# A change to a kernel

A Trainium2 kernel in Tile for eight cores. Each change is traced through the code before it is run; then its result is given, and at the end why.

## The reference

~~~python
import jax, jax.numpy as jnp
from jax import lax
import numpy as np
D_MODEL = 2048
BATCH = 1
SEQ = 256
DEPTH = 1
D_MIX = D_MODEL
D_LRU = D_MIX // 2
D_RET = D_MIX - D_LRU
LRU_BLOCKS = 8
LRU_BLOCK_W = D_LRU // LRU_BLOCKS
CONV_W = 4
LRU_C = 8.0
RET_HEADS = 8
RET_HD = D_RET // RET_HEADS
CHUNK = 128
ROPE_BASE = 10000.0
D_FF = ((8 * D_MODEL + 3 * 256 - 1) // (3 * 256)) * 256
EPS = 1e-6
SPLITS = (D_LRU, 2 * D_LRU, 2 * D_LRU + D_RET, 2 * D_LRU + 2 * D_RET, 2 * D_LRU + 3 * D_RET)
D_IN = 2 * D_LRU + 4 * D_RET
kernel_name = "hymba_rglru_retention_hybrid"
def rmsnorm(x, w):
    xf = x.astype(jnp.float32)
    y = xf * lax.rsqrt(jnp.mean(xf * xf, axis=-1, keepdims=True) + EPS)
    return (y * w.astype(jnp.float32)).astype(x.dtype)
def causal_depthwise_conv(x, w, b):
    S = x.shape[1]
    xp = jnp.pad(x, ((0, 0), (CONV_W - 1, 0), (0, 0)))
    y = b
    for tap in range(CONV_W):
        y = y + xp[:, tap:tap + S, :] * w[tap]
    return y
def rg_lru(u, wa, ba, wx, bx, lam):
    B, S, _ = u.shape
    uf = u.astype(jnp.float32)
    ub = uf.reshape(B, S, LRU_BLOCKS, LRU_BLOCK_W)
    r = jax.nn.sigmoid(jnp.einsum('bsnc,ncd->bsnd', ub, wa.astype(jnp.float32)).reshape(B, S, D_LRU) + ba)
    i = jax.nn.sigmoid(jnp.einsum('bsnc,ncd->bsnd', ub, wx.astype(jnp.float32)).reshape(B, S, D_LRU) + bx)
    log_a = LRU_C * r * jax.nn.log_sigmoid(lam.astype(jnp.float32))
    a = jnp.exp(log_a)
    b = jnp.sqrt(-jnp.expm1(2.0 * log_a)) * (i * uf)
    def combine(left, right):
        a1, b1 = left
        a2, b2 = right
        return a1 * a2, a2 * b1 + b2
    _, h = lax.associative_scan(combine, (a, b), axis=1)
    return h.astype(u.dtype)
def rope(t, cos, sin):
    half = t.shape[-1] // 2
    t1, t2 = t[..., :half], t[..., half:]
    c = cos[None, :, None, :]
    s = sin[None, :, None, :]
    return jnp.concatenate([t1 * c - t2 * s, t1 * s + t2 * c], axis=-1)
def retention(q, k, v, g, gn_w):
    B, S, _ = q.shape
    H, Dh, C = RET_HEADS, RET_HD, CHUNK
    N = S // C
    f32 = jnp.float32
    pos = jnp.arange(S, dtype=f32)
    inv_freq = ROPE_BASE ** (-jnp.arange(0, Dh, 2, dtype=f32) / Dh)
    ang = pos[:, None] * inv_freq[None, :]
    cos, sin = jnp.cos(ang), jnp.sin(ang)
    qh = rope(q.astype(f32).reshape(B, S, H, Dh), cos, sin)
    kh = rope(k.astype(f32).reshape(B, S, H, Dh), cos, sin) * (Dh ** -0.5)
    vh = v.astype(f32).reshape(B, S, H, Dh)
    qc = qh.reshape(B, N, C, H, Dh)
    kc = kh.reshape(B, N, C, H, Dh)
    vc = vh.reshape(B, N, C, H, Dh)
    log_gamma = jnp.log1p(-jnp.exp2(-5.0 - jnp.arange(H, dtype=f32)))
    idx = jnp.arange(C)
    diff = idx[:, None] - idx[None, :]
    causal = diff >= 0
    decay = jnp.where(causal[None], jnp.exp(log_gamma[:, None, None] * jnp.where(causal, diff, 0)[None].astype(f32)), 0.0)
    scores = jnp.einsum('bnqhd,bnkhd->bnhqk', qc, kc) * decay[None, None]
    inner = jnp.einsum('bnhqk,bnkhe->bnqhe', scores, vc)
    zeta = jnp.exp(log_gamma[None, :] * (C - 1 - idx).astype(f32)[:, None])
    kv = jnp.einsum('bnkhd,bnkhe->bnhde', kc * zeta[:, :, None], vc)
    chunk_decay = jnp.exp(log_gamma * C)[:, None, None]
    def step(R, kv_n):
        return R * chunk_decay + kv_n, R
    _, R_prev = lax.scan(step, jnp.zeros((B, H, Dh, Dh), f32), jnp.moveaxis(kv, 1, 0))
    R_prev = jnp.moveaxis(R_prev, 0, 1)
    xi = jnp.exp(log_gamma[None, :] * (idx + 1).astype(f32)[:, None])
    cross = jnp.einsum('bnqhd,bnhde->bnqhe', qc * xi[:, :, None], R_prev)
    o = (inner + cross).reshape(B, S, H, Dh)
    mu = jnp.mean(o, axis=-1, keepdims=True)
    var = jnp.mean(jnp.square(o - mu), axis=-1, keepdims=True)
    on = ((o - mu) * lax.rsqrt(var + EPS)).reshape(B, S, D_RET) * gn_w.astype(f32)
    return (jax.nn.silu(g.astype(f32)) * on).astype(q.dtype)
def setup_float32(seed: int = 0) -> dict:
    key = jax.random.key(0)
    ks = jax.random.split(key, 20)
    f32 = jnp.float32
    def nrm(k, shape, scale):
        return jax.random.normal(k, shape, f32) * scale
    u = jax.random.uniform(ks[8], (DEPTH, D_LRU), f32, 0.9, 0.999)
    s = u ** (1.0 / LRU_C)
    lru_lambda = jnp.log(s) - jnp.log1p(-s)
    return {
        "x": nrm(ks[0], (BATCH, SEQ, D_MODEL), 1.0),
        "ln1_w": 1.0 + nrm(ks[1], (DEPTH, D_MODEL), 0.02),
        "w_in": nrm(ks[2], (DEPTH, D_MODEL, D_IN), D_MODEL ** -0.5),
        "conv_w": nrm(ks[3], (DEPTH, CONV_W, D_LRU), CONV_W ** -0.5),
        "conv_b": nrm(ks[4], (DEPTH, D_LRU), 0.01),
        "gate_a_w": nrm(ks[5], (DEPTH, LRU_BLOCKS, LRU_BLOCK_W, LRU_BLOCK_W), LRU_BLOCK_W ** -0.5),
        "gate_a_b": nrm(ks[6], (DEPTH, D_LRU), 0.01),
        "gate_x_w": nrm(ks[7], (DEPTH, LRU_BLOCKS, LRU_BLOCK_W, LRU_BLOCK_W), LRU_BLOCK_W ** -0.5),
        "gate_x_b": nrm(ks[9], (DEPTH, D_LRU), 0.01),
        "lru_lambda": lru_lambda,
        "ret_gn_w": 1.0 + nrm(ks[10], (DEPTH, D_RET), 0.02),
        "w_out": nrm(ks[11], (DEPTH, D_MIX, D_MODEL), D_MIX ** -0.5),
        "ln2_w": 1.0 + nrm(ks[12], (DEPTH, D_MODEL), 0.02),
        "w_ffn_gate": nrm(ks[13], (DEPTH, D_MODEL, D_FF), D_MODEL ** -0.5),
        "w_ffn_up": nrm(ks[14], (DEPTH, D_MODEL, D_FF), D_MODEL ** -0.5),
        "w_ffn_down": nrm(ks[15], (DEPTH, D_FF, D_MODEL), D_FF ** -0.5),
        "final_norm_w": 1.0 + nrm(ks[16], (D_MODEL,), 0.02),
    }
def reference_float32(x, ln1_w, w_in, conv_w, conv_b, gate_a_w, gate_a_b, gate_x_w, gate_x_b,
              lru_lambda, ret_gn_w, w_out, ln2_w, w_ffn_gate, w_ffn_up, w_ffn_down, final_norm_w):
    h = x
    for l in range(DEPTH):
        u = rmsnorm(h, ln1_w[l])
        proj = jnp.einsum('bsd,de->bse', u, w_in[l])
        lru_x, lru_g, q, k, v, ret_g = jnp.split(proj, SPLITS, axis=-1)
        lru_x = causal_depthwise_conv(lru_x, conv_w[l], conv_b[l])
        y_lru = rg_lru(lru_x, gate_a_w[l], gate_a_b[l], gate_x_w[l], gate_x_b[l], lru_lambda[l])
        y_lru = y_lru * jax.nn.gelu(lru_g)
        y_ret = retention(q, k, v, ret_g, ret_gn_w[l])
        y = jnp.concatenate([y_lru, y_ret], axis=-1)
        h = h + jnp.einsum('bse,ed->bsd', y, w_out[l])
        u = rmsnorm(h, ln2_w[l])
        ff = jax.nn.silu(jnp.einsum('bsd,df->bsf', u, w_ffn_gate[l])) * jnp.einsum('bsd,df->bsf', u, w_ffn_up[l])
        h = h + jnp.einsum('bsf,fd->bsd', ff, w_ffn_down[l])
    return rmsnorm(h, final_norm_w)
_drawn_inputs = setup_float32
def setup_float32(seed=0):
    import zlib
    import numpy as np
    out = dict(_drawn_inputs(seed))
    spreads = {}
    factors = {'ln1_w': 2.929,
     'conv_b': 9.048,
     'gate_a_b': 64.0,
     'gate_x_b': 64.0,
     'ret_gn_w': 6.952,
     'ln2_w': 4.275,
     'final_norm_w': 8.456}
    for name, (base, spread) in spreads.items():
        noise = np.random.default_rng([zlib.crc32(name.encode()), seed]).standard_normal(out[name].shape)
        drawn = base * np.exp(spread * noise) if base else spread * noise
        out[name] = __import__('jax').numpy.asarray(drawn.astype(out[name].dtype))
    for name, factor in factors.items():
        out[name] = (out[name] * factor).astype(out[name].dtype)
    return out
def setup_inputs():
    return {k: jnp.asarray(v).astype(jnp.bfloat16) for k, v in setup_float32(0).items()}
def reference(**inputs):
    out = reference_float32(**{k: v.astype(jnp.float32) for k, v in inputs.items()})
    return jax.tree.map(lambda v: v.astype(jnp.bfloat16), out)
~~~

## The kernel

This version passes the check below.

~~~python
from contextlib import ExitStack
import numpy as np
import concourse.bass as bass
from concourse import mybir
from concourse.libnrt import PhysicalAddress, get_dma_mask_from_physical, logical_to_physical_core_id
F32 = mybir.dt.float32
BF = mybir.dt.bfloat16
AF = mybir.ActivationFunctionType
OP = mybir.AluOpType
AX = mybir.AxisListType
G8 = [list(range(8))]
EPS = 1e-6
SYNC = mybir.DependencyInfo(mybir.DependencyClass.Sync, mybir.DependencyReason.DATA)
POOL = [mybir.EngineType.Pool]
LNEXP = "natural_log_exp_and_others"
def input_shard_spec():
    a = ("core_a", "core_b", "hbm")
    b = ("hbm", "core_a", "core_b")
    return {
        "x": (None, None, "hbm"),
        "ln1_w": (None, "hbm"),
        "w_in": (None, "hbm", None),
        "conv_w": (None, None, a),
        "conv_b": (None, a),
        "gate_a_w": (None, a, None, None),
        "gate_a_b": (None, a),
        "gate_x_w": (None, a, None, None),
        "gate_x_b": (None, a),
        "lru_lambda": (None, a),
        "ret_gn_w": (None, a),
        "w_out": (None, None, b),
        "ln2_w": (None, b),
        "w_ffn_gate": (None, None, a),
        "w_ffn_up": (None, None, a),
        "w_ffn_down": (None, None, b),
        "final_norm_w": (b,),
    }
def _tables():
    pos = np.arange(256, dtype=np.float64)
    inv = 10000.0 ** (-np.arange(0, 128, 2, dtype=np.float64) / 128)
    ang = inv[:, None] * pos[None, :]
    cos, sin = np.cos(ang), np.sin(ang)
    rope = np.stack([np.concatenate([cos, cos], 0), np.concatenate([sin, -sin], 0)], 1)
    lg = np.log1p(-np.exp2(-5.0 - np.arange(8, dtype=np.float64)))
    k = np.arange(128)[:, None]
    q = np.arange(256)[None, :]
    d = q - k
    m = np.where(d >= 0, np.exp(lg[:, None, None] * np.maximum(d, 0)[None]), 0.0) * 128 ** -0.5
    return rope.astype(np.float32), m.astype(np.float32)
def kernel(tc, ins, outs):
    nc = tc.nc
    out = outs[0]
    V, A, T, P, S = nc.vector, nc.scalar, nc.tensor, nc.gpsimd, nc.sync
    rope_np, mask_np = _tables()
    rope_d = nc.inline_tensor(rope_np, name="rope_tab")
    mask_d = nc.inline_tensor(mask_np, name="mask_tab")
    ident_d = nc.inline_tensor(np.eye(128, dtype=np.float32), name="identf")
    with (
        tc.sbuf_pool(name="c", bufs=1) as C,
        tc.tile_pool(name="w", bufs=2) as W,
        tc.tile_pool(name="ps", bufs=1, space=bass.MemoryType.PSUM) as PS,
        ExitStack() as ES,
    ):
        ES.enter_context(tc.manual_schedule())
        def load(dst, src, dep=None):
            d = S.dma_start(out=dst, in_=src)
            if dep is not None:
                tc.add_manual_dep(d.ins, dep.ins.name, SYNC, reason="load order")
            return d
        def mm(ps, lhsT, rhs, start, stop):
            T.matmul(ps, lhsT=lhsT, rhs=rhs, start=start, stop=stop, skip_group_check=True)
        xs = [C.tile([128, 1024], BF, name=f"x{t}") for t in range(2)]
        pid = S.partition_id()
        rows1 = C.tile([8, 128], BF, name="rows1")
        rows2 = C.tile([11, 128], BF, name="rows2")
        identf = C.tile([128, 128], F32, name="identf_s")
        A.dma_start(out=xs[0][:], in_=ins["x"][0, 0:128, :])
        A.dma_start(out=rows1[:], in_=ins["ln1_w"][0, :].rearrange("(r p) -> r p", p=128))
        A.dma_start(out=identf[:], in_=ident_d[:, :])
        A.dma_start(out=xs[1][:], in_=ins["x"][0, 128:256, :])
        A.preload_act_table_set(LNEXP)
        ba = A.partition_id() & 1
        wi = [C.tile([128, 8, 256], BF, name=f"wi{s}", tag="b4", bufs=6) for s in range(6)]
        ORDER = (0, 1, 5, 2, 3, 4)
        w_in = ins["w_in"][0].rearrange("(c p) n -> p c n", p=128)
        gw = C.tile([128, 2, 128], BF, name="gw")
        rope = C.tile([128, 2, 256], F32, name="rope")
        mask = C.tile([128, 256], F32, name="mask")
        pair = nc.s_assert_within(pid >> 1, 0, 3)
        def load_wi(s):
            load(wi[s][:], w_in[:, :, bass.ds(pair * 256 + 1024 * s, 256)])
        for q in ORDER[:3]:
            load_wi(q)
        xr = C.tile([128, 2, 256], BF, name="xr")
        wo = C.tile([128, 16, 256], BF, name="wo")
        wo_src = ins["w_out"][0].rearrange("(c p) n -> p c n", p=128)
        WI = [(wi[s][:], w_in[:, :, bass.ds(pair * 256 + 1024 * s, 256)]) for s in (2, 3, 4)]
        MASK = (mask[:], mask_d[bass.ds(pid, 1), :, :].rearrange("o p q -> (o p) q"))
        ROPE = (rope[:], rope_d[:, :, :])
        XR = (xr[:], ins["x"][0].rearrange("(t p) n -> p t n", p=128)[:, :, bass.ds(pair * 256, 256)])
        WO = [(wo[:, 8 * h:8 * h + 8, :], wo_src[:, 8 * h:8 * h + 8, :]) for h in range(2)]
        wf = C.tile([128, 16, 1408], BF, name="wf")
        dst_h = wf[:].rearrange("p (c h) n -> p h c n", h=2)
        sg = ins["w_ffn_gate"][0].rearrange("(c h p) n -> p h c n", p=128, h=2)
        su = ins["w_ffn_up"][0].rearrange("(c h p) n -> p h c n", p=128, h=2)
        PIECES = []
        for lo, w, off in ((0, 384, 0), (384, 320, 768)):
            for h in range(2):
                for q in range(2):
                    k = slice(4 * q, 4 * q + 4)
                    PIECES.append((dst_h[:, h, k, off:off + w], sg[:, h, k, lo:lo + w]))
                    PIECES.append((dst_h[:, h, k, off + w:off + 2 * w], su[:, h, k, lo:lo + w]))
        yL = C.tile([128, 8, 256], BF, name="yL")
        yR = C.tile([128, 8, 256], BF, name="yR")
        hH = [C.tile([128, 8, 256], BF, name=f"hH{i}") for i in range(2)]
        s2a = C.tile([128, 8, 2], F32, name="s2a")
        fA = [C.tile([128 if t < 5 else 64, 8, 256], BF, name=f"fA{t}") for t in range(6)]
        oA = [C.tile([128, 8, 256], BF, name=f"oA{t}") for t in range(2)]
        oS = [C.tile([128, 8, 1], F32, name=f"oS{t}") for t in range(2)]
        land = [C.tile([128, 260 if i == 0 else 256], BF, name=f"land{i}") for i in range(6)]
        shared = [yL[:], yR[:], hH[0][:], hH[1][:], s2a[:], *(f[:] for f in fA), oA[0][:], oA[1][:], *(x[:] for x in land), oS[0][:], oS[1][:]]
        L0 = 13
        cc = ES.enter_context(tc.collective(replica_groups=G8, shared_outs=shared, sems=len(shared)))
        P.dma_start(out=rows2[0:4, :], in_=ins["conv_w"][0, :, :])
        for i, n in enumerate(("conv_b", "gate_a_b", "gate_x_b", "lru_lambda", "ret_gn_w")):
            P.dma_start(out=rows2[4 + i:5 + i, :], in_=ins[n][:, :])
        P.dma_start(out=rows2[9:11, :], in_=ins["ln2_w"][0, :].rearrange("(r p) -> r p", p=128))
        P.dma_start(out=gw[:, 0, :], in_=ins["gate_a_w"][0, 0])
        P.dma_start(out=gw[:, 1, :], in_=ins["gate_x_w"][0, 0])
        def send(k, src, dst):
            inc = cc.remote_dma_broadcast_einops(dst, src, remote_sem=cc.sems[k], repeat="R p f -> S p R f")
            cc.wait_inc(cc.sems[k], inc, acquire=[dst])
        def send_pair(i, src):
            for arm in tc.SwitchCoreId(POOL, n=128):
                me, to = (logical_to_physical_core_id(q) for q in (arm.logical, arm.logical ^ 1))
                pa, m = PhysicalAddress.from_phys(to), get_dma_mask_from_physical(me, to)
                cc.remote_dma(land[i][:], src, remote_sem=cc.sems[L0 + i], pid=pa.pnc, routing_id=pa.rid, dma_engine_mask=m)
                cc.wait_inc(cc.sems[L0 + i], m.bit_count(), acquire=[land[i][:]])
        wz = C.tile([128, 256], BF, name="wz")
        V.memset(wz[:], 0.0)
        ones = C.tile([128, 128], BF, name="ones")
        V.memset(ones[:], 1.0)
        eps = C.tile([128, 2], F32, name="eps")
        V.memset(eps[:, 0:1], EPS)
        V.memset(eps[:, 1:2], 1e-37)
        xp = C.tile([128, 259], BF, name="xp")
        V.memset(xp[:, 0:3], 0.0)
        def warm(n):
            ps = PS.tile([128, 256], F32, name="warm", tag="sm", bufs=2)
            for _ in range(n):
                T.matmul(ps[:], lhsT=wz[:, 0:128], rhs=wz[:], start=True, stop=True)
        bv = V.partition_id() & 1
        warm(12)
        identb = C.tile([128, 128], BF, name="identb_s")
        V.tensor_copy(identb[:], identf[:])
        def to_cols(rows, n, name):
            ps = PS.tile([128, n], BF, name=name + "p", tag="sm", bufs=2)
            T.transpose(ps[:], rows[:], identb[0:n, 0:n])
            c = C.tile([128, n], F32, name=name)
            V.tensor_copy(c[:], ps[:])
            return c
        def rs_col(dst, ss):
            n = ss.shape[1]
            t = W.tile([128, 2], F32, name="rst", tag="rst", bufs=2)
            A.activation(t[:, 0:n], ss, AF.Ln, scale=1.0 / 2048, bias=eps[:, 0:1])
            A.activation(dst, t[:, 0:n], AF.Exp, scale=-0.5)
        def bc_tok(col2, name):
            ps = PS.tile([128, 256], F32, name=name + "p", tag="sm", bufs=2)
            for t in range(2):
                T.matmul(ps[:, 128 * t:128 * t + 128], lhsT=col2[:, t:t + 1].broadcast_to([128, 128]), rhs=identf[:], start=True, stop=True)
            sb = C.tile([128, 256], F32, name=name)
            A.copy(sb[:], ps[:])
            return sb
        ln1 = to_cols(rows1, 8, "ln1")
        snd = [C.tile([128, 260 if i == 0 else 256], BF, name=f"snd{i}") for i in range(6)]
        ss = snd[0][:, 256:260].bitcast(F32)
        xT = C.tile([128, 8, 256], BF, name="xT")
        junk = W.tile([128, 1024], BF, name="junk", bufs=1)
        def transposes(t, g):
            tp = PS.tile([128, 4, 128], BF, name="tp", tag="mm" if t else "tp", bufs=4 if t else 2)
            for i in range(4):
                c = 4 * g + i
                T.transpose(tp[:, i, :], xs[t][:, 128 * c:128 * c + 128], identb[:])
            return tp
        tps = {(0, g): transposes(0, g) for g in range(2)}
        warm(2)
        tps.update({(1, g): transposes(1, g) for g in range(2)})
        A.activation(junk[:], xs[0][:], AF.Square, accum_out=ss[:, 0:1])
        for t, g in ((0, 0), (1, 0), (1, 1)):
            V.tensor_tensor(xT[:, 4 * g:4 * g + 4, 128 * t:128 * t + 128], tps[t, g][:],
                            ln1[:, 4 * g:4 * g + 4].unsqueeze(2).broadcast_to([128, 4, 128]), OP.mult)
        for i in range(4):
            A.activation(xT[:, 4 + i, 0:128], tps[0, 1][:, i, :], AF.Copy, scale=ln1[:, 4 + i:5 + i])
        A.activation(junk[:], xs[1][:], AF.Square, accum_out=ss[:, 1:2])
        warm(2)
        l1 = C.tile([128, 8], F32, name="l1")
        def full(name, n=256, dt=F32):
            return C.tile([128, n], dt, name=name)
        sec = {}
        BEHIND = [WI[0:1], WI[1:2], [WI[2], MASK], [ROPE, WO[0]], [XR, WO[1]], PIECES[0:2]]
        def part(i, mid=None):
            s = ORDER[i]
            ps = PS.tile([128, 2, 256], F32, name=f"pj{s}", tag="mm", bufs=4)
            res = None
            for j in range(2):
                for c in range(8):
                    if (j, c) == (1, 4) and mid is not None:
                        res = mid()
                    if s == 4:
                        mm(ps[:, j, :], xT[:, c, 128 * j:128 * j + 128], wi[s][:, c, :], j == 0 and c == 0, False)
                    else:
                        mm(ps[:, j, :], wi[s][:, c, 128 * j:128 * j + 128], xT[:, c, :], j == 0 and c == 0, False)
            if s == 4:
                e = A.copy(snd[i][:].rearrange("p (t f) -> p t f", t=2), ps[:, :, bass.ds((1 - ba) * 128, 128)])
            else:
                e = A.copy(snd[i][:, 0:256], ps[:, bass.ds(1 - ba, 1), :].rearrange("p a f -> p (a f)"))
            send_pair(i, snd[i][:])
            sec[i] = ps
            for p in BEHIND[i]:
                load(*p, dep=e)
            return res
        def add(i):
            ps = sec[i]
            if ORDER[i] == 4:
                r = land[i][:].rearrange("p (t f) -> p t f", t=2).unsqueeze(2).broadcast_to([128, 2, 2, 128])
                mm(ps[:].rearrange("p t (h f) -> p t h f", h=2), identb[:], r, False, True)
                return ps
            mm(ps[:], identb[:], land[i][:, 0:256].unsqueeze(1).broadcast_to([128, 2, 256]), False, True)
            return ps[:, bass.ds(bv, 1), :].rearrange("p a f -> p (a f)")
        part(0)
        part(1)
        sst = C.tile([128, 2], F32, name="sst")
        V.tensor_tensor(sst[:], ss, land[0][:, 256:260].bitcast(F32), OP.add)
        rs1 = C.tile([128, 2], F32, name="rs1")
        rs_col(rs1[:], sst[:])
        cols = to_cols(rows2, 11, "cols")
        lam = cols[:, 7:8]
        A.activation(l1[:, 0:1], lam, AF.Abs)
        A.activation(l1[:, 1:2], l1[:, 0:1], AF.Exp, scale=-1.0)
        A.activation(l1[:, 2:3], l1[:, 1:2], AF.Ln, bias=1.0)
        A.preload_act_table(AF.Tanh)
        dw = C.tile([128, 4, 128], BF, name="dw")
        for k in range(4):
            V.tensor_scalar(dw[:, k, :], identb[:], cols[:, k:k + 1], None, OP.mult)
        hb = C.tile([128, 3], F32, name="hb")
        V.tensor_scalar(hb[:, 0:2], cols[:, 5:7], 0.5, None, OP.mult)
        V.tensor_scalar(hb[:, 2:3], cols[:, 8:9], 0.5, None, OP.mult)
        maskr, mask1 = full("maskr"), full("mask1", 128)
        rsq = C.tile([128, 2], F32, name="rsq")
        V.tensor_tensor(rsq[:], rs1[:], rs1[:], OP.mult)
        def mid2():
            return bc_tok(rs1, "rb1"), add(0), add(1)
        rb1, p0, p1 = part(2, mid2)
        V.tensor_tensor(xp[:, 3:259], p0, rb1[:], OP.mult)
        P.tensor_tensor(maskr[:], mask[:], rb1[:], OP.mult)
        P.tensor_tensor(mask1[:], mask[:, 0:128], rb1[:, 128:256], OP.mult)
        V.scalar_tensor_tensor(l1[:, 3:4], lam, 0.0, l1[:, 2:3], OP.min, OP.subtract)
        V.tensor_scalar(l1[:, 4:5], l1[:, 3:4], 4.0, None, OP.mult)
        V.tensor_scalar(l1[:, 5:6], l1[:, 3:4], -4.0, None, OP.mult)
        hc, nhc = l1[:, 4:5], l1[:, 5:6]
        up = PS.tile([128, 256], F32, name="up", tag="sm", bufs=2)
        for k in range(4):
            mm(up[:], dw[:, k, :], xp[:, k:k + 256], k == 0, k == 3)
        u = full("u", dt=BF)
        A.activation(u[:], up[:], AF.Identity, bias=cols[:, 4:5])
        g1, g2 = full("g1"), full("g2")
        V.tensor_tensor(g1[:], p1, rb1[:], OP.mult)
        A.activation(g2[:], g1[:], AF.Square)
        V.scalar_tensor_tensor(g2[:], g2[:], 1.0 / 0.044715, g1[:], OP.add, OP.mult)
        gps = PS.tile([128, 2, 256], F32, name="gps", tag="mm", bufs=4)
        def mid3():
            for j in range(2):
                mm(gps[:, j, :], gw[:, j, :], u[:], True, True)
            return add(2)
        p2 = part(3, mid3)
        th = C.tile([128, 2, 256], F32, name="th")
        for j in range(2):
            A.activation(th[:, j, :], gps[:, j, :], AF.Tanh, bias=hb[:, j:j + 1], scale=0.5)
        r1, r2 = full("r1"), full("r2")
        V.tensor_tensor(r1[:], p2, rb1[:], OP.mult)
        a_t, tz, a2 = full("a_t"), full("tz"), full("a2")
        A.activation(a_t[:], th[:, 0, :], AF.Exp, bias=hc, scale=hc)
        A.activation(tz[:], th[:, 0, :], AF.Tanh, bias=nhc, scale=nhc)
        A.activation(a2[:], a_t[:], AF.Square)
        A.activation(r2[:], r1[:], AF.Tanh, scale=0.5)
        A.activation(g2[:], g2[:], AF.Tanh, scale=0.044715 * 0.7978845608028654)
        iu, m = full("iu"), full("m")
        V.scalar_tensor_tensor(iu[:], th[:, 1, :], 1.0, u[:], OP.add, OP.mult)
        V.scalar_tensor_tensor(m[:], a2[:], 1.0, tz[:], OP.add, OP.mult)
        rot = {}
        def rotate(i, p):
            s = ORDER[i]
            t1 = W.tile([128, 256], F32, name="t1")
            t2 = W.tile([128, 256], F32, name="t2")
            ps = sec[i]
            V.tensor_tensor(t1[:], p, rope[:, 0, :], OP.mult)
            V.tensor_tensor(t2[0:64, :], ps[64:128, bass.ds(bv, 1), :].rearrange("p a f -> p (a f)"), rope[64:128, 1, :], OP.mult)
            V.tensor_tensor(t2[64:128, :], ps[0:64, bass.ds(bv, 1), :].rearrange("p a f -> p (a f)"), rope[0:64, 1, :], OP.mult)
            rot[s] = full(f"rot{s}", dt=BF)
            V.tensor_tensor(rot[s][:], t1[:], t2[:], OP.add)
        q3 = part(4, lambda: add(3))
        A.preload_act_table_set(LNEXP)
        A.activation(m[:], m[:], AF.Ln, bias=eps[:, 1:2])
        A.activation(m[:], m[:], AF.Exp, scale=0.5)
        rotate(3, q3)
        V.scalar_tensor_tensor(r1[:], r2[:], 1.0, r1[:], OP.add, OP.mult)
        V.scalar_tensor_tensor(g1[:], g2[:], 1.0, g1[:], OP.add, OP.mult)
        k4 = part(5, lambda: add(4))
        warm(6)
        rotate(4, k4)
        V.tensor_tensor(iu[:], iu[:], m[:], OP.mult)
        hs = full("hs")
        V.tensor_tensor_scan(hs[:], a_t[:], iu[:], 0.0, OP.mult, OP.add)
        sp = PS.tile([128, 512], F32, name="sp", tag="mm", bufs=4)
        vc = C.tile([128, 2, 128], BF, name="vc")
        vf = C.tile([128, 2, 128], F32, name="vf")
        vm = C.tile([128, 2], F32, name="vm")
        sd0 = full("sd0", dt=BF)
        sd1 = full("sd1", 128, BF)
        pv = add(5)
        mm(sp[:, 0:256], rot[3][:, 0:128], rot[2][:], True, True)
        mm(sp[:, 256:384], rot[3][:, 128:256], rot[2][:, 128:256], True, True)
        warm(6)
        V.scalar_tensor_tensor(sd0[:], sp[:, 0:256], rsq[:, 0:1], maskr[:], OP.mult, OP.mult)
        V.scalar_tensor_tensor(sd1[:], sp[:, 256:384], rsq[:, 1:2], mask1[:], OP.mult, OP.mult)
        for t in range(2):
            A.activation(vf[:, t, :], pv[:, t, bass.ds(ba * 128, 128)], AF.Copy, accum_out=vm[:, t:t + 1])
            V.tensor_scalar(vm[:, t:t + 1], vm[:, t:t + 1], -1.0 / 128, None, OP.mult)
            V.tensor_scalar(vc[:, t, :], vf[:, t, :], vm[:, t:t + 1], None, OP.add)
        yl = full("yl", dt=BF)
        yl_done = V.scalar_tensor_tensor(yl[:], hs[:], 0.25, g1[:], OP.mult, OP.mult)
        send(0, yl[:], yL[:])
        for p in PIECES[2:4]:
            load(*p, dep=yl_done)
        op = PS.tile([128, 256], F32, name="op", tag="mm", bufs=4)
        mm(op[:], vc[:, 0, :], sd0[:], True, False)
        mm(op[:, 128:256], vc[:, 1, :], sd1[:], False, True)
        sq = full("sq", dt=BF)
        A.activation(sq[:], op[:], AF.Square)
        vp = PS.tile([128, 256], F32, name="vp", tag="sm", bufs=2)
        T.matmul(vp[:], lhsT=ones[:], rhs=sq[:], start=True, stop=True)
        og = full("og")
        V.scalar_tensor_tensor(og[:], op[:], hb[:, 2:3], r1[:], OP.mult, OP.mult)
        sd = full("sd")
        A.activation(sd[:], vp[:], AF.Ln, scale=1.0 / 128, bias=eps[:, 0:1])
        A.activation(sd[:], sd[:], AF.Exp, scale=-0.5)
        yr = full("yr", dt=BF)
        yr_done = V.tensor_tensor(yr[:], sd[:], og[:], OP.mult)
        send(1, yr[:], yR[:])
        for p in PIECES[4:6]:
            load(*p, dep=yr_done)
        hw = [full(f"hw{i}", dt=BF) for i in range(2)]
        hb_ = [full(f"hbf{i}", dt=BF) for i in range(2)]
        hq = [full(f"hq{i}", dt=BF) for i in range(2)]
        hps = []
        for i in range(2):
            ps = PS.tile([128, 256], F32, name=f"hp{i}", tag="mm", bufs=4)
            hps.append(ps)
            for t in range(2):
                mm(ps[:, 128 * t:128 * t + 128], xr[:, t, 128 * i:128 * i + 128], identb[:], t == 0, False)
            for c in range(8):
                mm(ps[:], wo[:, c, 128 * i:128 * i + 128], yL[:, c, :], False, False)
        warm(4)
        for i in range(2):
            ps = hps[i]
            for c in range(8):
                mm(ps[:], wo[:, 8 + c, 128 * i:128 * i + 128], yR[:, c, :], False, c == 7)
            h_done = V.tensor_scalar(hw[i][:], ps[:], cols[:, 9 + i:10 + i], None, OP.mult)
            send(2 + i, hw[i][:], hH[i][:])
            A.activation(hq[i][:], ps[:], AF.Square)
        sps = PS.tile([128, 2], F32, name="sps", tag="sm", bufs=2)
        for t in range(2):
            for i in range(2):
                mm(sps[:, t:t + 1], hq[i][:, 128 * t:128 * t + 128], ones[:, 0:1], i == 0, i == 1)
        s2 = C.tile([128, 2], F32, name="s2")
        V.tensor_copy(s2[:], sps[:])
        send(4, s2[:], s2a[:])
        for i in range(2):
            A.copy(hb_[i][:], hps[i][:])
        fw = full("fw", dt=BF)
        for n, p in enumerate(PIECES[6:]):
            load(*p, dep=h_done if n == 0 else None)
        wd = [C.tile([128, 8, 256], BF, name=f"wd{t}", tag="b4", bufs=6) for t in range(6)]
        dsrc = ins["w_ffn_down"][0].rearrange("(r q) n -> q r n", r=8)
        for t in range(5):
            load(wd[t][:], dsrc[128 * t:128 * t + 128])
        load(wd[5][0:64], dsrc[640:704])
        load(fw[:], ins["final_norm_w"][:].rearrange("(o n) -> o n", o=1).broadcast_to([128, 256]))
        warm(10)
        pss = {}
        COL = {"G0": 0, "G1": 128, "G2": 256, "U0": 384, "U1": 512, "U2": 640,
               "G3": 768, "G4": 896, "M": 1024, "U3": 1152, "U4": 1280}
        def ffmm(names, h):
            if names not in pss:
                pss[names] = PS.tile([128, 2, 256], F32, name="fp" + names[0], tag="mm", bufs=4)
            ps = pss[names]
            for c in range(8):
                kt = 2 * (4 * (c & 1) + (c >> 1)) + h
                for j, n in enumerate(names):
                    mm(ps[:, j, :], wf[:, kt, COL[n]:COL[n] + 128], hH[h][:, c, :],
                       h == 0 and c == 0 and j == 0, h == 1 and c == 7 and j == len(names) - 1)
        def ffev(t, gate, ups):
            n = gate.shape[0]
            gt = W.tile([128, 256], F32, name="gt", bufs=2)
            ut = W.tile([128, 256], F32, name="ut", bufs=2)
            st = W.tile([128, 256], F32, name="st", bufs=2)
            ff = W.tile([128, 256], BF, name="ff", bufs=6)
            V.tensor_tensor(gt[0:n, :], gate, rb2[0:n, :], OP.mult)
            A.activation(st[0:n, :], gt[0:n, :], AF.Silu)
            lo = 0
            for src, p0 in ups:
                k = src.shape[0]
                V.tensor_tensor(ut[lo:lo + k, :], src, rb2[p0:p0 + k, :], OP.mult)
                lo += k
            V.tensor_tensor(ff[0:n, :], ut[0:n, :], st[0:n, :], OP.mult)
            send(5 + t, ff[0:n, :], fA[t][:])
        A3 = [("G0", "U0"), ("G1", "U1"), ("G2", "U2")]
        for names in A3:
            ffmm(names, 0)
        s2t = C.tile([128, 2], F32, name="s2t")
        V.tensor_reduce(s2t[:], s2a[:].rearrange("p r t -> p t r"), AX.X, OP.add)
        rs2 = C.tile([128, 2], F32, name="rs2")
        rs_col(rs2[:], s2t[:])
        rb2 = bc_tok(rs2, "rb2")
        A.preload_act_table(AF.Silu)
        for t, names in enumerate(A3):
            ffmm(names, 1)
            ffev(t, pss[names][:, 0, :], [(pss[names][:, 1, :], 0)])
        mx, p3, p4 = ("M",), ("G3", "U3"), ("G4", "U4")
        for names in (mx, p3, p4):
            for h in range(2):
                ffmm(names, h)
            if names == p3:
                ffev(3, pss[p3][:, 0, :], [(pss[mx][64:128, 0, :], 64), (pss[p3][0:64, 1, :], 0)])
        ffev(4, pss[p4][:, 0, :], [(pss[p3][64:128, 1, :], 64), (pss[p4][0:64, 1, :], 0)])
        ffev(5, pss[mx][0:64, 0, :], [(pss[p4][64:128, 1, :], 64)])
        A.preload_act_table_set(LNEXP)
        for t in range(2):
            dp = PS.tile([128, 256], F32, name=f"dp{t}", tag="mm", bufs=4)
            for i in range(2):
                mm(dp[:, 128 * i:128 * i + 128], hb_[i][:, 128 * t:128 * t + 128], identb[:], i == 0, False)
            for f in range(6):
                n = 128 if f < 5 else 64
                for r in range(8):
                    mm(dp[:], fA[f][0:n, r, 128 * t:128 * t + 128], wd[f][0:n, r, :], False, f == 5 and r == 7)
            oc = C.tile([128, 256], BF, name=f"oc{t}")
            os_ = C.tile([128, 1], F32, name=f"os{t}")
            j2 = W.tile([128, 256], F32, name="j2", bufs=1)
            V.tensor_tensor(oc[:], dp[:], fw[:], OP.mult)
            send(11 + t, oc[:], oA[t][:])
            A.activation(j2[:], dp[:], AF.Square, accum_out=os_[:])
            send(L0 + 6 + t, os_[:], oS[t][:])
            st3 = C.tile([128, 1], F32, name=f"st3{t}")
            V.tensor_reduce(st3[:], oS[t][:].rearrange("p r t -> p t r"), AX.X, OP.add)
            rs3 = C.tile([128, 1], F32, name=f"rs3{t}")
            rs_col(rs3[:], st3[:])
            of = C.tile([128, 2, 4, 256], BF, name=f"of{t}", tag="b4", bufs=6)
            src = oA[t][:].rearrange("p (q b) f -> p b q f", b=2)
            dst = out[0, 128 * t:128 * t + 128, :].rearrange("p (b q f) -> p b q f", b=2, q=4)
            def store(eng, b, q):
                eng.dma_start(out=dst[:, b, q:q + 2, :], in_=of[:, b, q:q + 2, :])
            A.activation(of[:, 1, 2:4, :], src[:, 1, 2:4, :], AF.Copy, scale=rs3[:])
            for b, q in ((0, 0), (0, 2), (1, 0)):
                V.tensor_scalar(of[:, b, q:q + 2, :], src[:, b, q:q + 2, :], rs3[:], None, OP.mult)
            store(S, 0, 0)
            store(S, 0, 2)
            store(A, 1, 2)
            store(A, 1, 0)
~~~

## The check

Each version is built for the chip and then run in the instruction-level simulator with its race detector on. The run must end, and the outputs must be finite and agree with the reference within bounds. A version can fail by a data race, a semaphore race, a deadlock, NaN or inf, wrong values, a read of memory that it has not written, or a refusal by the build. The simulator fills memory that was never written with NaN and refuses most reads of bytes that still belong to an earlier tile. Tile gives a tile its slot at its first write; tiles of one tag take their slots in the order in which the code first writes them, while other ready work may be reordered; a deadlock over slots is found when the kernel is built.

## Change 1, to the kernel above

~~~diff
--- before.py
+++ after.py
@@ -114,11 +114,10 @@
         yR = C.tile([128, 8, 256], BF, name="yR")
         hH = [C.tile([128, 8, 256], BF, name=f"hH{i}") for i in range(2)]
         s2a = C.tile([128, 8, 2], F32, name="s2a")
-        fA = [C.tile([128 if t < 5 else 64, 8, 256], BF, name=f"fA{t}") for t in range(6)]
-        oA = [C.tile([128, 8, 256], BF, name=f"oA{t}") for t in range(2)]
-        oS = [C.tile([128, 8, 1], F32, name=f"oS{t}") for t in range(2)]
-        land = [C.tile([128, 260 if i == 0 else 256], BF, name=f"land{i}") for i in range(6)]
-        shared = [yL[:], yR[:], hH[0][:], hH[1][:], s2a[:], *(f[:] for f in fA), oA[0][:], oA[1][:], *(x[:] for x in land), oS[0][:], oS[1][:]]
+        fA = [C.tile([128, 8 if t < 5 else 4, 256], BF, name=f"fA{t}") for t in range(6)]
+        oA = [C.tile([128, 8, 129], F32, name=f"oA{t}") for t in range(2)]
+        land = [C.tile([128, 130], F32, name="land0"), *(C.tile([128, 256], BF, name=f"land{i}") for i in range(1, 6))]
+        shared = [yL[:], yR[:], hH[0][:], hH[1][:], s2a[:], *(f[:] for f in fA), oA[0][:], oA[1][:], *(x[:] for x in land)]
         L0 = 13
         cc = ES.enter_context(tc.collective(replica_groups=G8, shared_outs=shared, sems=len(shared)))
         P.dma_start(out=rows2[0:4, :], in_=ins["conv_w"][0, :, :])
@@ -127,8 +126,8 @@
         P.dma_start(out=rows2[9:11, :], in_=ins["ln2_w"][0, :].rearrange("(r p) -> r p", p=128))
         P.dma_start(out=gw[:, 0, :], in_=ins["gate_a_w"][0, 0])
         P.dma_start(out=gw[:, 1, :], in_=ins["gate_x_w"][0, 0])
-        def send(k, src, dst):
-            inc = cc.remote_dma_broadcast_einops(dst, src, remote_sem=cc.sems[k], repeat="R p f -> S p R f")
+        def send(k, src, dst, pat="R p f -> S p R f", **sizes):
+            inc = cc.remote_dma_broadcast_einops(dst, src, remote_sem=cc.sems[k], repeat=pat, **sizes)
             cc.wait_inc(cc.sems[k], inc, acquire=[dst])
         def send_pair(i, src):
             for arm in tc.SwitchCoreId(POOL, n=128):
@@ -136,6 +135,16 @@
                 pa, m = PhysicalAddress.from_phys(to), get_dma_mask_from_physical(me, to)
                 cc.remote_dma(land[i][:], src, remote_sem=cc.sems[L0 + i], pid=pa.pnc, routing_id=pa.rid, dma_engine_mask=m)
                 cc.wait_inc(cc.sems[L0 + i], m.bit_count(), acquire=[land[i][:]])
+        def send_root(k, src, dst):
+            for arm in tc.SwitchCoreId(POOL, n=128):
+                r = arm.logical % 8
+                ids = [logical_to_physical_core_id(arm.logical - r + q) for q in range(8)]
+                m = [get_dma_mask_from_physical(q, ids[0]) for q in ids]
+                if r:
+                    pa = PhysicalAddress.from_phys(ids[0])
+                    cc.remote_dma(dst[:, r, :], src, remote_sem=cc.sems[k], pid=pa.pnc, routing_id=pa.rid, dma_engine_mask=m[r])
+                else:
+                    cc.wait_inc(cc.sems[k], sum(q.bit_count() for q in m[1:]), acquire=[dst])
         wz = C.tile([128, 256], BF, name="wz")
         V.memset(wz[:], 0.0)
         ones = C.tile([128, 128], BF, name="ones")
@@ -172,8 +181,10 @@
             A.copy(sb[:], ps[:])
             return sb
         ln1 = to_cols(rows1, 8, "ln1")
-        snd = [C.tile([128, 260 if i == 0 else 256], BF, name=f"snd{i}") for i in range(6)]
-        ss = snd[0][:, 256:260].bitcast(F32)
+        snd = [C.tile([128, 130], F32, name="snd0"), *(C.tile([128, 256], BF, name=f"snd{i}") for i in range(1, 6))]
+        ss = snd[0][:, 128:130]
+        def bf(tiles, i):
+            return tiles[i][:, 0:128].bitcast(BF) if i == 0 else tiles[i][:]
         xT = C.tile([128, 8, 256], BF, name="xT")
         junk = W.tile([128, 1024], BF, name="junk", bufs=1)
         def transposes(t, g):
@@ -197,7 +208,7 @@
         def full(name, n=256, dt=F32):
             return C.tile([128, n], dt, name=name)
         sec = {}
-        BEHIND = [WI[0:1], WI[1:2], [WI[2], MASK], [ROPE, WO[0]], [XR, WO[1]], PIECES[0:2]]
+        BEHIND = [WI[0:1], [WI[1], PIECES[0]], [WI[2], MASK, PIECES[1]], [ROPE, WO[0]], [XR, WO[1]], PIECES[2:4]]
         def part(i, mid=None):
             s = ORDER[i]
             ps = PS.tile([128, 2, 256], F32, name=f"pj{s}", tag="mm", bufs=4)
@@ -211,9 +222,9 @@
                     else:
                         mm(ps[:, j, :], wi[s][:, c, 128 * j:128 * j + 128], xT[:, c, :], j == 0 and c == 0, False)
             if s == 4:
-                e = A.copy(snd[i][:].rearrange("p (t f) -> p t f", t=2), ps[:, :, bass.ds((1 - ba) * 128, 128)])
+                e = A.copy(bf(snd, i).rearrange("p (t f) -> p t f", t=2), ps[:, :, bass.ds((1 - ba) * 128, 128)])
             else:
-                e = A.copy(snd[i][:, 0:256], ps[:, bass.ds(1 - ba, 1), :].rearrange("p a f -> p (a f)"))
+                e = A.copy(bf(snd, i), ps[:, bass.ds(1 - ba, 1), :].rearrange("p a f -> p (a f)"))
             send_pair(i, snd[i][:])
             sec[i] = ps
             for p in BEHIND[i]:
@@ -222,15 +233,15 @@
         def add(i):
             ps = sec[i]
             if ORDER[i] == 4:
-                r = land[i][:].rearrange("p (t f) -> p t f", t=2).unsqueeze(2).broadcast_to([128, 2, 2, 128])
-                mm(ps[:].rearrange("p t (h f) -> p t h f", h=2), identb[:], r, False, True)
+                mm(ps[:, :, bass.ds(bt * 128, 128)], identb[:], bf(land, i).rearrange("p (t f) -> p t f", t=2), False, True)
                 return ps
-            mm(ps[:], identb[:], land[i][:, 0:256].unsqueeze(1).broadcast_to([128, 2, 256]), False, True)
+            mm(ps[:, bass.ds(bt, 1), :].rearrange("p a f -> p (a f)"), identb[:], bf(land, i), False, True)
             return ps[:, bass.ds(bv, 1), :].rearrange("p a f -> p (a f)")
         part(0)
         part(1)
+        bt = T.partition_id() & 1
         sst = C.tile([128, 2], F32, name="sst")
-        V.tensor_tensor(sst[:], ss, land[0][:, 256:260].bitcast(F32), OP.add)
+        V.tensor_tensor(sst[:], ss, land[0][:, 128:130], OP.add)
         rs1 = C.tile([128, 2], F32, name="rs1")
         rs_col(rs1[:], sst[:])
         cols = to_cols(rows2, 11, "cols")
@@ -244,7 +255,7 @@
             V.tensor_scalar(dw[:, k, :], identb[:], cols[:, k:k + 1], None, OP.mult)
         hb = C.tile([128, 3], F32, name="hb")
         V.tensor_scalar(hb[:, 0:2], cols[:, 5:7], 0.5, None, OP.mult)
-        V.tensor_scalar(hb[:, 2:3], cols[:, 8:9], 0.5, None, OP.mult)
+        V.tensor_scalar(hb[:, 2:3], cols[:, 8:9], -0.5 / 128, None, OP.mult)
         maskr, mask1 = full("maskr"), full("mask1", 128)
         rsq = C.tile([128, 2], F32, name="rsq")
         V.tensor_tensor(rsq[:], rs1[:], rs1[:], OP.mult)
@@ -303,38 +314,36 @@
         A.activation(m[:], m[:], AF.Ln, bias=eps[:, 1:2])
         A.activation(m[:], m[:], AF.Exp, scale=0.5)
         rotate(3, q3)
-        V.scalar_tensor_tensor(r1[:], r2[:], 1.0, r1[:], OP.add, OP.mult)
-        V.scalar_tensor_tensor(g1[:], g2[:], 1.0, g1[:], OP.add, OP.mult)
         k4 = part(5, lambda: add(4))
         warm(6)
+        P.tensor_tensor(iu[:], iu[:], m[:], OP.mult)
         rotate(4, k4)
-        V.tensor_tensor(iu[:], iu[:], m[:], OP.mult)
-        hs = full("hs")
-        V.tensor_tensor_scan(hs[:], a_t[:], iu[:], 0.0, OP.mult, OP.add)
         sp = PS.tile([128, 512], F32, name="sp", tag="mm", bufs=4)
         vc = C.tile([128, 2, 128], BF, name="vc")
-        vf = C.tile([128, 2, 128], F32, name="vf")
-        vm = C.tile([128, 2], F32, name="vm")
+        vs = C.tile([128, 2], F32, name="vs")
         sd0 = full("sd0", dt=BF)
         sd1 = full("sd1", 128, BF)
         pv = add(5)
         mm(sp[:, 0:256], rot[3][:, 0:128], rot[2][:], True, True)
         mm(sp[:, 256:384], rot[3][:, 128:256], rot[2][:, 128:256], True, True)
-        warm(6)
+        warm(8)
+        for t in range(2):
+            A.activation(junk[:, 0:128], pv[:, t, bass.ds(ba * 128, 128)], AF.Copy, accum_out=vs[:, t:t + 1])
+        for t in range(2):
+            A.activation(vc[:, t, :], pv[:, t, bass.ds(ba * 128, 128)], AF.Identity, scale=-128.0, bias=vs[:, t:t + 1])
+        V.scalar_tensor_tensor(r1[:], r2[:], 1.0, r1[:], OP.add, OP.mult)
         V.scalar_tensor_tensor(sd0[:], sp[:, 0:256], rsq[:, 0:1], maskr[:], OP.mult, OP.mult)
         V.scalar_tensor_tensor(sd1[:], sp[:, 256:384], rsq[:, 1:2], mask1[:], OP.mult, OP.mult)
-        for t in range(2):
-            A.activation(vf[:, t, :], pv[:, t, bass.ds(ba * 128, 128)], AF.Copy, accum_out=vm[:, t:t + 1])
-            V.tensor_scalar(vm[:, t:t + 1], vm[:, t:t + 1], -1.0 / 128, None, OP.mult)
-            V.tensor_scalar(vc[:, t, :], vf[:, t, :], vm[:, t:t + 1], None, OP.add)
+        hs = full("hs")
+        V.tensor_tensor_scan(hs[:], a_t[:], iu[:], 0.0, OP.mult, OP.add)
+        V.scalar_tensor_tensor(g1[:], g2[:], 1.0, g1[:], OP.add, OP.mult)
         yl = full("yl", dt=BF)
         yl_done = V.scalar_tensor_tensor(yl[:], hs[:], 0.25, g1[:], OP.mult, OP.mult)
         send(0, yl[:], yL[:])
-        for p in PIECES[2:4]:
-            load(*p, dep=yl_done)
         op = PS.tile([128, 256], F32, name="op", tag="mm", bufs=4)
         mm(op[:], vc[:, 0, :], sd0[:], True, False)
         mm(op[:, 128:256], vc[:, 1, :], sd1[:], False, True)
+        warm(2)
         sq = full("sq", dt=BF)
         A.activation(sq[:], op[:], AF.Square)
         vp = PS.tile([128, 256], F32, name="vp", tag="sm", bufs=2)
@@ -342,7 +351,7 @@
         og = full("og")
         V.scalar_tensor_tensor(og[:], op[:], hb[:, 2:3], r1[:], OP.mult, OP.mult)
         sd = full("sd")
-        A.activation(sd[:], vp[:], AF.Ln, scale=1.0 / 128, bias=eps[:, 0:1])
+        A.activation(sd[:], vp[:], AF.Ln, scale=1.0 / 128 ** 3, bias=eps[:, 0:1])
         A.activation(sd[:], sd[:], AF.Exp, scale=-0.5)
         yr = full("yr", dt=BF)
         yr_done = V.tensor_tensor(yr[:], sd[:], og[:], OP.mult)
@@ -352,19 +361,21 @@
         hw = [full(f"hw{i}", dt=BF) for i in range(2)]
         hb_ = [full(f"hbf{i}", dt=BF) for i in range(2)]
         hq = [full(f"hq{i}", dt=BF) for i in range(2)]
-        hps = []
+        hps = [PS.tile([128, 256], F32, name=f"hp{i}", tag="mm", bufs=4) for i in range(2)]
+        def wout(i, c0, c1):
+            for c in range(c0, c1):
+                mm(hps[i][:], wo[:, c, 128 * i:128 * i + 128], yL[:, c, :] if c < 8 else yR[:, c - 8, :], False, c == 15)
+        warm(8)
         for i in range(2):
-            ps = PS.tile([128, 256], F32, name=f"hp{i}", tag="mm", bufs=4)
-            hps.append(ps)
             for t in range(2):
-                mm(ps[:, 128 * t:128 * t + 128], xr[:, t, 128 * i:128 * i + 128], identb[:], t == 0, False)
-            for c in range(8):
-                mm(ps[:], wo[:, c, 128 * i:128 * i + 128], yL[:, c, :], False, False)
-        warm(4)
+                mm(hps[i][:, 128 * t:128 * t + 128], xr[:, t, 128 * i:128 * i + 128], identb[:], t == 0, False)
+        wout(0, 0, 8)
+        wout(1, 0, 4)
         for i in range(2):
             ps = hps[i]
-            for c in range(8):
-                mm(ps[:], wo[:, 8 + c, 128 * i:128 * i + 128], yR[:, c, :], False, c == 7)
+            if i == 1:
+                wout(1, 4, 8)
+            wout(i, 8, 16)
             h_done = V.tensor_scalar(hw[i][:], ps[:], cols[:, 9 + i:10 + i], None, OP.mult)
             send(2 + i, hw[i][:], hH[i][:])
             A.activation(hq[i][:], ps[:], AF.Square)
@@ -382,10 +393,13 @@
             load(*p, dep=h_done if n == 0 else None)
         wd = [C.tile([128, 8, 256], BF, name=f"wd{t}", tag="b4", bufs=6) for t in range(6)]
         dsrc = ins["w_ffn_down"][0].rearrange("(r q) n -> q r n", r=8)
-        for t in range(5):
-            load(wd[t][:], dsrc[128 * t:128 * t + 128])
-        load(wd[5][0:64], dsrc[640:704])
-        load(fw[:], ins["final_norm_w"][:].rearrange("(o n) -> o n", o=1).broadcast_to([128, 256]))
+        def load_wd(t, dep=None):
+            if t < 5:
+                load(wd[t][:], dsrc[128 * t:128 * t + 128], dep)
+                return
+            for r in range(8):
+                load(wd[5][16 * r:16 * r + 16, 0:4, :], dsrc[640:704, r, :].rearrange("(a p) n -> p a n", p=16))
+            load(fw[:], ins["final_norm_w"][:].rearrange("(o n) -> o n", o=1).broadcast_to([128, 256]))
         warm(10)
         pss = {}
         COL = {"G0": 0, "G1": 128, "G2": 256, "U0": 384, "U1": 512, "U2": 640,
@@ -412,8 +426,14 @@
                 k = src.shape[0]
                 V.tensor_tensor(ut[lo:lo + k, :], src, rb2[p0:p0 + k, :], OP.mult)
                 lo += k
-            V.tensor_tensor(ff[0:n, :], ut[0:n, :], st[0:n, :], OP.mult)
-            send(5 + t, ff[0:n, :], fA[t][:])
+            done = V.tensor_tensor(ff[0:n, :], ut[0:n, :], st[0:n, :], OP.mult)
+            if n == 128:
+                send(5 + t, ff[:], fA[t][:])
+            else:
+                send(5 + t, ff[0:n, :], fA[t][:], "R (a p) f -> S (R p) a f", sizes={"a": 4})
+            return done
+        for t in range(2):
+            V.memset(oA[t][:, 1:8, :], 0.0)
         A3 = [("G0", "U0"), ("G1", "U1"), ("G2", "U2")]
         for names in A3:
             ffmm(names, 0)
@@ -425,7 +445,9 @@
         A.preload_act_table(AF.Silu)
         for t, names in enumerate(A3):
             ffmm(names, 1)
-            ffev(t, pss[names][:, 0, :], [(pss[names][:, 1, :], 0)])
+            load_wd(t, ffev(t, pss[names][:, 0, :], [(pss[names][:, 1, :], 0)]))
+        for t in range(3, 6):
+            load_wd(t)
         mx, p3, p4 = ("M",), ("G3", "U3"), ("G4", "U4")
         for names in (mx, p3, p4):
             for h in range(2):
@@ -435,27 +457,35 @@
         ffev(4, pss[p4][:, 0, :], [(pss[p3][64:128, 1, :], 64), (pss[p4][0:64, 1, :], 0)])
         ffev(5, pss[mx][0:64, 0, :], [(pss[p4][64:128, 1, :], 64)])
         A.preload_act_table_set(LNEXP)
+        dps = [PS.tile([128, 256], F32, name=f"dp{t}", tag="mm", bufs=4) for t in range(2)]
+        def down(t, f):
+            n = 8 if f < 5 else 4
+            for r in range(n):
+                mm(dps[t][:], fA[f][:, r, 128 * t:128 * t + 128], wd[f][:, r, :], False, f == 5 and r == n - 1)
+        def residual(t):
+            for i in range(2):
+                mm(dps[t][:, 128 * i:128 * i + 128], hb_[i][:, 128 * t:128 * t + 128], identb[:], i == 0, False)
+        residual(0)
+        for f in range(5):
+            down(0, f)
+        residual(1)
+        down(1, 0)
+        down(0, 5)
         for t in range(2):
-            dp = PS.tile([128, 256], F32, name=f"dp{t}", tag="mm", bufs=4)
-            for i in range(2):
-                mm(dp[:, 128 * i:128 * i + 128], hb_[i][:, 128 * t:128 * t + 128], identb[:], i == 0, False)
-            for f in range(6):
-                n = 128 if f < 5 else 64
-                for r in range(8):
-                    mm(dp[:], fA[f][0:n, r, 128 * t:128 * t + 128], wd[f][0:n, r, :], False, f == 5 and r == 7)
-            oc = C.tile([128, 256], BF, name=f"oc{t}")
-            os_ = C.tile([128, 1], F32, name=f"os{t}")
+            dp = dps[t]
+            if t == 1:
+                for f in (1, 2, 3, 4, 5):
+                    down(1, f)
             j2 = W.tile([128, 256], F32, name="j2", bufs=1)
-            V.tensor_tensor(oc[:], dp[:], fw[:], OP.mult)
-            send(11 + t, oc[:], oA[t][:])
-            A.activation(j2[:], dp[:], AF.Square, accum_out=os_[:])
-            send(L0 + 6 + t, os_[:], oS[t][:])
+            V.tensor_tensor(oA[t][:, 0, 0:128].bitcast(BF), dp[:], fw[:], OP.mult)
+            A.activation(j2[:], dp[:], AF.Square, accum_out=oA[t][:, 0, 128:129])
+            send_root(11 + t, oA[t][:, 0, :], oA[t][:])
             st3 = C.tile([128, 1], F32, name=f"st3{t}")
-            V.tensor_reduce(st3[:], oS[t][:].rearrange("p r t -> p t r"), AX.X, OP.add)
+            V.tensor_reduce(st3[:], oA[t][:, :, 128:129].rearrange("p r t -> p t r"), AX.X, OP.add)
             rs3 = C.tile([128, 1], F32, name=f"rs3{t}")
             rs_col(rs3[:], st3[:])
             of = C.tile([128, 2, 4, 256], BF, name=f"of{t}", tag="b4", bufs=6)
-            src = oA[t][:].rearrange("p (q b) f -> p b q f", b=2)
+            src = oA[t][:, :, 0:128].bitcast(BF).rearrange("p (q b) f -> p b q f", b=2)
             dst = out[0, 128 * t:128 * t + 128, :].rearrange("p (b q f) -> p b q f", b=2, q=4)
             def store(eng, b, q):
                 eng.dma_start(out=dst[:, b, q:q + 2, :], in_=of[:, b, q:q + 2, :])
~~~

### Trace

1. Hunks in order.
- `fA[5]` becomes [128,4,256]. `oA` becomes F32 [128,8,129], `oS` goes, and `land0` becomes F32 [128,130].
- `send` takes a pattern. `send_root` is new, on sems 11 and 12.
- `snd0` becomes F32 with a `bf` view, and `BEHIND` is reordered.
- `add` writes one half of the `pj` bank through `bt`.
- `hb[:,2]`, `vc` and the `sd` scale are rescaled. The `iu` product moves to Pool.
- `wout` reorders the PE work; warms change.
- `wd` loads move behind `ffev`, `wd[5]` gets 16-row blocks, and `oA` gets a memset.
- `down`/`residual` interleave `dp0` and `dp1`; the tail reads `oA`.

2. Semaphores. `shared` holds 5+6+2+6 = 19 entries. `L0 = 13`, so the pairs use 13..18 and `oA` uses 11 and 12. The removed `L0 + 6 + t` would be 19 and 20, and nothing names them now. No index is shared.

3. First exchange. `snd0` is 130*4 = 520 bytes, the same as 260 bf16. `bf(snd, 0)` covers bytes 0..511, written by `A.copy`. `ss` covers 512..519, written by the two `accum_out` operations. Both come before `send_pair(0, ...)`. On receipt `land[0][:, 128:130]` matches. Every byte has a writer.

4. Does `add` update the half that is read? The sender copies half `1 - ba`, which is the partner's parity. The receiver's `bt` is its own parity, as are `bv` and `ba`. For `ORDER[i] == 4` the columns are `bt * 128`, and the rhs is [128,2,128], equal to the output. The untouched half is never read: `rotate` uses `bv`, and the copies of `pv` use `ba`. `bt` is assigned after `part(1)`; the first call is in `mid2` inside `part(2)`. The output is fp32 within one 2 KiB bank, start False, on bits set by the earlier matmuls, so it adds. Closed.

5. Loads. `PIECES[0]` goes behind part 1, `[1]` behind part 2, `[2:4]` behind part 5, `[4:6]` behind `yr_done`, and the remainder at `PIECES[6:]`. All 16 pieces load. `WI[0]` is s=2, used by part 3, and its load is behind part 0. No cycle.

6. Retention scaling. `vc = -128*v + sum = -128*(v - mean)`. Then `op` is -128 times the old value, and `hb[:,2]` carries `-0.5 / 128`, which cancels scale and sign. The sum in `vp` is 128² larger; `1/128**3` restores the mean square before EPS. The bias column `vs[:, t]` comes from the accumulator of an earlier ScalarE instruction; the language's dependency tracking supplies that wait. `junk[:, 0:128]` is only a sink.

7. `P.tensor_tensor(iu...)` has three SBUF operands, legal for Pool, which has no PSUM access. It follows the `m` Exp by tracked data, and the scan reads `iu` afterwards. `r1` is finished before `og`, `g1` before `yl`. Pool sits behind the wait for `land[5]`, and that partner's send depends on nothing from `iu`. No circle.

8. `wout`. Both tiles open with `t == 0` start in their own banks. For i=0, c runs 0..7, then 8..15; for i=1, 0..3, then 4..7 and 8..15. Stop is at 15. Each c appears once per tile.

9. Last FFN piece. Source row is `a*16+p`, a in 0..3, p in 0..15. It goes to partition `16*R+p`, index a. `wd[5]` at partition `16*r+p`, index a, takes `dsrc[640 + 16*a + p, r]`. For r=0: partitions 0..15; r=3: 48..63; r=7: 112..127. All 128 partitions and four indices are filled. `down` runs four full-height matmuls with stop at r=3. `**sizes` forwards `sizes={"a": 4}`. Whether the helper takes that keyword is not printed.

10. Slots of `b4`. Six `wi`, then six `wd`, then `of0`, `of1`. `wd0` is last read by `down(1, 0)`, issued before `down(0, 5)` and before `of0`. `of1` follows the other readers. `wd` loads wait for `done` from `ffev`, which needs only PIECES queued earlier on S. No deadlock.

11. Slots of `mm`. After G0, G1, G2, M come G3, G4, dp0, dp1. dp1 can need G3's slot, released by `ffev(4)` on V, whose inputs PE issued before `residual(0)`. PE waits, but V does not wait for dp1. Each dp has one start, in its own bank; the second column half finds clear bits and overwrites.

12. `send_root`. Can a remote row meet the root's memset? `V.memset(oA[t][:, 1:8, :], 0.0)` precedes every `ffev` on V. The root's `ff` therefore follows it; its broadcast waits on that V instruction. A peer's `oA` row needs its `dp`, hence all `fA` waits, root's included. The Trainium skill calls VectorE's queue strict FIFO, and the Pool wait on `ff` covers the earlier V tick. So memset precedes arrival.

13. Counts. On r=1..7 the sender uses `m[r]`; r=0 waits for the sum over `m[1:]`. The root waits for every increment that can come, so a partial count cannot pass. Senders write `dst[:, r, :]`, [128,129] from [128,129]. Row 0 is local. Disjoint bytes.

14. What do the seven other cores produce? They never receive rows: they hold row 0 plus zeros. Their `st3` sums a positive partial value, so `rs3` is finite and nothing is unwritten. Their `out` is nevertheless incomplete. Core 0 holds all eight rows in rank order, and `src` with `(q b)` restores the columns as before. Which core's `out` is compared is not printed. The memset makes the others finite only, which fits a result taken from core 0; a comparison on every core would give wrong values.

15. Bitcasts in the tail: `oA[:, :, 0:128]` has outer step 129 words, 258 bf16, and a contiguous inner dimension. Column 128 holds the fp32 accumulator output. Both writers precede the send, which reads the whole row.

16. No fault follows from the printed lines. The riskiest access is the remote write into `oA` rows cleared by V, closed by the `fA` dependence of step 12. The remaining doubts are the output of non-root cores and the arms that wait only on the root. The forecast is a pass.

Verdict before the run: it passes the check (chance of passing: 75 in 100).

### Result

The version passed the check.

## Why change 1 passed

A near version produced NaN or inf:

~~~text
concourse.bass_interp.WorkerFailure: Worker process crashed during simulation: 2 (exit code 1), 3 (exit code 1), 5 (exit code 1), 6 (exit code 1), 8 (exit code 1)
Worker 2 raised bass_rust.NonfiniteError: oA0_152 has 2 nan elements, 0.006056201550387597%
(The other workers' errors are in this exception's `raised`, and on stderr.)
~~~

From that version to this one (the hunks that bear on the fault; 9 others are left out):

~~~diff
--- before.py
+++ after.py
@@ -116,6 +116,6 @@
         s2a = C.tile([128, 8, 2], F32, name="s2a")
         fA = [C.tile([128, 8 if t < 5 else 4, 256], BF, name=f"fA{t}") for t in range(6)]
-        oA = [C.tile([128, 8, 258], BF, name=f"oA{t}") for t in range(2)]
-        land = [C.tile([128, 260 if i == 0 else 256], BF, name=f"land{i}") for i in range(6)]
+        oA = [C.tile([128, 8, 129], F32, name=f"oA{t}") for t in range(2)]
+        land = [C.tile([128, 130], F32, name="land0"), *(C.tile([128, 256], BF, name=f"land{i}") for i in range(1, 6))]
         shared = [yL[:], yR[:], hH[0][:], hH[1][:], s2a[:], *(f[:] for f in fA), oA[0][:], oA[1][:], *(x[:] for x in land)]
         L0 = 13
@@ -471,13 +478,13 @@
                     down(1, f)
             j2 = W.tile([128, 256], F32, name="j2", bufs=1)
-            V.tensor_tensor(oA[t][:, 0, 0:256], dp[:], fw[:], OP.mult)
-            A.activation(j2[:], dp[:], AF.Square, accum_out=oA[t][:, 0, 256:258].bitcast(F32))
+            V.tensor_tensor(oA[t][:, 0, 0:128].bitcast(BF), dp[:], fw[:], OP.mult)
+            A.activation(j2[:], dp[:], AF.Square, accum_out=oA[t][:, 0, 128:129])
             send_root(11 + t, oA[t][:, 0, :], oA[t][:])
             st3 = C.tile([128, 1], F32, name=f"st3{t}")
-            V.tensor_reduce(st3[:], oA[t][:, :, 256:258].bitcast(F32).rearrange("p r t -> p t r"), AX.X, OP.add)
+            V.tensor_reduce(st3[:], oA[t][:, :, 128:129].rearrange("p r t -> p t r"), AX.X, OP.add)
             rs3 = C.tile([128, 1], F32, name=f"rs3{t}")
             rs_col(rs3[:], st3[:])
             of = C.tile([128, 2, 4, 256], BF, name=f"of{t}", tag="b4", bufs=6)
-            src = oA[t][:, :, 0:256].rearrange("p (q b) f -> p b q f", b=2)
+            src = oA[t][:, :, 0:128].bitcast(BF).rearrange("p (q b) f -> p b q f", b=2)
             dst = out[0, 128 * t:128 * t + 128, :].rearrange("p (b q f) -> p b q f", b=2, q=4)
             def store(eng, b, q):
~~~

The fragile place is the row in `oA` that packs bf16 outputs and one fp32 sum.

The near version declared `oA` as BF [128, 8, 258] and wrote `accum_out=oA[t][:, 0, 256:258].bitcast(F32)`. The two 16-bit halves of each fp32 sum then count as bf16 elements. The low half is arbitrary mantissa bits; where its eight exponent bits are all ones and its fraction is nonzero, it reads as NaN, though the sum is finite.

The message fits: 2 / 33024 = 0.006056%, and 33024 = 128*258, the size of `oA[t][:, 0, :]`. The whole tile would be 264192. The checked access is likely the source of `send_root`; the message does not name it.

The passing version declares `oA` F32 [128, 8, 129] and writes the sum natively to column 128. The bf16 pairs go through `.bitcast(BF)`; read as fp32, a pair takes its exponent from its upper bf16, so it is finite when that value is. The rule, that finiteness is judged in the access's dtype, is inferred from the message and these lines.

The kernel before the change sent `snd[0]`, a BF tile with fp32 sums in columns 256:260, and passed. Likely no low half there had the pattern; the message does not show it.

The message stops the near version only over the bytes' view. Its behaviour on a chip is not run.

The trace in hindsight. The forecast was right, but the trace did not see the risk the dtype change removes. Step 15 came nearest: it checked strides and writers, not how packed bits read as a dtype.

Step 7 is false: "Pool sits behind the wait for `land[5]`". `cc.wait_inc` by default executes nothing and holds no engine; later accesses of `land[5]` wait.

Step 10 is loose in "`wd` loads wait for `done` from `ffev`". Only t = 0, 1, 2 get a dep; `load_wd(t)` for 3 to 5 passes none, so those loads are held behind `ffev` by coming later in S's queue. Also "needs only PIECES" is false: `ffev` needs `hH` and `rb2`, hence `s2a`.

Steps 9 and 14 left `sizes` handling and the compared core open; the pass settles both: the keyword is taken, and incomplete outputs on the other cores do not fail the check.

To carry over. When a change packs an fp32 value into a bf16 tile through `bitcast`, check how every later access of the whole row reads those bits: the low half can be a bf16 NaN, while finite bf16 pairs held in an F32 tile read as finite.
